# A change to a kernel

A Trainium2 kernel in raw Bass. Each change is traced through the code before it is run; then its result is given, and at the end why.

## The inputs

From the reference program:

~~~python
D_MODEL = 1024
BATCH = 1
SEQ = 256
DEPTH = 2
D_MIX = D_MODEL
GROUP_W = D_MIX // 4
MLA_HEADS = 4
MLA_NOPE = 64
MLA_ROPE = 32
MLA_V = GROUP_W // MLA_HEADS
MLA_Q_LORA = 192
MLA_KV_LORA = 128
ML_HEADS = 4
ML_DH = GROUP_W // ML_HEADS
ML_CHUNK = 64
SC_CH = GROUP_W
SC_WIDTH = 3
DF_HEADS = 4
DF_V = GROUP_W // DF_HEADS
DF_DK = DF_V // 2
Q_BLOCK = 128
ROPE_THETA = 10000.0
N_EXPERTS = 16
N_GROUPS = 4
E_PER_GROUP = N_EXPERTS // N_GROUPS
TOPK_GROUPS = 1
TOP_K = 2
D_EXPERT = 256
DN_ALPHA = (2 * DEPTH) ** 0.25
DN_BETA = (8 * DEPTH) ** -0.25
LN_EPS = 1e-5
RMS_EPS = 1e-6
IN_SIZES = (
    MLA_Q_LORA, MLA_KV_LORA, MLA_ROPE,
    GROUP_W, GROUP_W, GROUP_W, ML_HEADS, ML_HEADS, GROUP_W,
    SC_CH, SC_CH, SC_CH,
    2 * DF_HEADS * DF_DK, 2 * DF_HEADS * DF_DK, DF_HEADS * DF_V,
)
IN_COLS = sum(IN_SIZES)
kernel_name = "hybrid_mla_mlstm_conv_diffattn_grouped_moe"
_drawn_inputs = setup_inputs
def setup_inputs(seed: int = 0) -> dict:
    key = jax.random.key(seed)
    ks = iter(jax.random.split(key, 32))
    f32 = jnp.float32
    L = DEPTH
    def nrm(shape, scale):
        return jax.random.normal(next(ks), shape, f32) * scale
    def gain(shape):
        return 1.0 + nrm(shape, 0.02)
    return {
        "x": nrm((BATCH, SEQ, D_MODEL), 1.0),
        "c": nrm((BATCH, D_MODEL), 1.0),
        "w_ada": nrm((L, D_MODEL, 6 * D_MODEL), 0.5 * D_MODEL ** -0.5),
        "b_ada": nrm((L, 6 * D_MODEL), 0.02),
        "w_in": nrm((L, D_MODEL, IN_COLS), D_MODEL ** -0.5),
        "mla_g_q": gain((L, MLA_Q_LORA)),
        "mla_g_kv": gain((L, MLA_KV_LORA)),
        "mla_w_uq": nrm((L, MLA_Q_LORA, MLA_HEADS * (MLA_NOPE + MLA_ROPE)), MLA_Q_LORA ** -0.5),
        "mla_w_ukv": nrm((L, MLA_KV_LORA, MLA_HEADS * (MLA_NOPE + MLA_V)), MLA_KV_LORA ** -0.5),
        "ml_b_i": nrm((L, ML_HEADS), 0.1),
        "ml_b_f": jnp.linspace(3.0, 6.0, ML_HEADS, dtype=f32)[None, :] + nrm((L, ML_HEADS), 0.1),
        "sc_w": nrm((L, SC_WIDTH, SC_CH), SC_WIDTH ** -0.5),
        "df_lq1": nrm((L, DF_DK), 0.1),
        "df_lk1": nrm((L, DF_DK), 0.1),
        "df_lq2": nrm((L, DF_DK), 0.1),
        "df_lk2": nrm((L, DF_DK), 0.1),
        "df_g": gain((L, DF_V)),
        "w_out": nrm((L, D_MIX, D_MODEL), DN_BETA * D_MIX ** -0.5),
        "ln1_g": gain((L, D_MODEL)),
        "ln1_b": nrm((L, D_MODEL), 0.02),
        "w_router": nrm((D_MODEL, N_EXPERTS), D_MODEL ** -0.5),
        "b_router": nrm((N_EXPERTS,), 0.01),
        "w1": nrm((L, N_EXPERTS, D_MODEL, D_EXPERT), D_MODEL ** -0.5),
        "w3": nrm((L, N_EXPERTS, D_MODEL, D_EXPERT), D_MODEL ** -0.5),
        "w2": nrm((L, N_EXPERTS, D_EXPERT, D_MODEL), DN_BETA * D_EXPERT ** -0.5),
        "ln2_g": gain((L, D_MODEL)),
        "ln2_b": nrm((L, D_MODEL), 0.02),
    }
def setup_inputs(seed=0):
    import zlib
    import numpy as np
    out = dict(_drawn_inputs(seed))
    spreads = {}
    factors = {'mla_g_q': 8.0,
     'mla_g_kv': 8.0,
     'mla_w_uq': 2.813,
     'ml_b_i': 3.382,
     'df_lq1': 5.457,
     'df_lk1': 4.554,
     'df_lq2': 8.0,
     'df_lk2': 6.02,
     'df_g': 8.0}
    for name, (base, spread) in spreads.items():
        noise = np.random.default_rng([zlib.crc32(name.encode()), seed]).standard_normal(out[name].shape)
        drawn = base * np.exp(spread * noise) if base else spread * noise
        out[name] = __import__('jax').numpy.asarray(drawn.astype(out[name].dtype))
    for name, factor in factors.items():
        out[name] = (out[name] * factor).astype(out[name].dtype)
    return out
~~~

## The kernel

This version passes the check below. Parts that the changes do not touch are left out, as marked.

~~~python
import math
from contextlib import ExitStack
import concourse.bass as bass
import numpy as np
from concourse import mybir
F32 = mybir.dt.float32
F32R = mybir.dt.float32r
BF16 = mybir.dt.bfloat16
I32 = mybir.dt.int32
ENG = mybir.EngineType
ALU = mybir.AluOpType
ACT = mybir.ActivationFunctionType
AX = mybir.AxisListType
P = 128
D = 1024
S = 256
NT = S // P
KC = D // P
DEPTH = 2
Q_LORA, KV_LORA, ROPE, NOPE = 192, 128, 32, 64
QK = NOPE + ROPE
NH = 4
DV = 64
DK = 32
GW = 256
N_EXP, N_GRP = 16, 4
F_EXP = 256
ALPHA = (2 * DEPTH) ** 0.25
LN_EPS = 1e-5
RMS_EPS = 1e-6
NEG = -1e30
W_IN_TILES = [(0, 256, "a"), (256, 96, "a2"), (2152, 256, "dq"), (2408, 256, "dk"), (2664, 256, "dv"),
              (1120, 264, "gates_o"), (864, 256, "mv"), (352, 256, "mq"), (608, 256, "mk"),
              (1384, 256, "cb"), (1640, 256, "cc"), (1896, 256, "ch")]
NW_IN = len(W_IN_TILES)
W_WIDTH = 264
W_SLOTS = 4
W_HI = 3
W_OUT_TILES = 4
W_TILES = NW_IN + W_OUT_TILES
E_SLOTS = 6
E_WORDS = KC * F_EXP
ADA_W = 1024
ADA_SLOTS = 3
ADA_COLS = 6 * D
ADA_TILES = KC * ADA_COLS // ADA_W
ADA_FIRST = KC * 2 * D // ADA_W
ADA_BETWEEN = {n: range(2 * (n - 1), 2 * n if n < NW_IN - 1 else ADA_TILES - ADA_FIRST) for n in range(1, NW_IN)}
ADA_AHEAD = 4
ADA_LATE = 2 * KC - 2 * ADA_AHEAD
COUNTS = 64
CAP = P
MOE_WORDS = (N_GRP * KC * CAP, N_GRP * D, 2 * S, 2 * S, 2 * S, 2 * S)
N_ARENA = 11080
C_GQ, C_GKV, C_DFG, C_L, C_BI, C_BF, C_SC = 0, 192, 320, 384, 512, 513, 514
N_CUR = 520
K_COS, K_SIN, K_PRIO, K_LI = 0, 2 * ROPE, 4 * ROPE, 4 * ROPE + N_EXP
K_IOTA = K_LI + 2 * DEPTH
N_CONST = K_IOTA + P
def lambda_init(l):
    return 0.8 - 0.6 * math.exp(-0.3 * l)
# ... lines 62 to 81 left out
def build(nc, a, out):
    ctx = ExitStack()
    with ctx:
        def sb(name, shape, dt=F32):
            return ctx.enter_context(nc.sbuf_tensor(name, shape, dt))
        def sem(name):
            return ctx.enter_context(nc.semaphore(name))
        bank = [ctx.enter_context(nc.psum_tensor(f"bank{i}", [P, 512], F32)) for i in range(8)]
# ... lines 90 to 94 left out
        sb("stretch", [P, (gate_at + u_bytes - nc.sbuf_base + 31) // 4 + 1])
        def at(name, shape, offset, dt=F32):
            return nc.alloc_sbuf_tensor_at(name, shape, dt, offset=offset)
        w_ring = [at(f"w_ring{i}", [P, KC, W_WIDTH], w_at + i * w_bytes) for i in range(W_SLOTS)]
# ... lines 99 to 113 left out
        zeros_bf = sb("zeros_bf", [P, 512], BF16)
        ones = sb("ones", [P, P])
# ... lines 116 to 120 left out
        mcol = sb("mcol", [P, 2, 2, KC])
# ... lines 122 to 128 left out
        def attention_buffer(*dims):
            lo = arena_used[0]
            arena_used[0] += math.prod(dims)
            flat = arena[:, lo:arena_used[0]]
            if len(dims) == 1:
                return flat
            names = "abc"[:len(dims)]
            return flat.rearrange(f"p ({' '.join(names)}) -> p {' '.join(names)}", **dict(zip(names, dims)))
# ... lines 137 to 195 left out
        def pair_rows(ap, n):
            return ap.unsqueeze(2).to_broadcast([P, ap.shape[1], n])
# ... lines 198 to 223 left out
        def lsem(name):
            s = sem(name)
            layer_sems.append(s)
            return s
# ... lines 228 to 230 left out
        mod_cols, mcol_ready = lsem("mod_cols"), lsem("mcol_ready")
        var_ready, rstd_ready, xn_ready = lsem("var_ready"), lsem("rstd_ready"), lsem("xn_ready")
        xt_done, ut_act, ut_dve = lsem("xt_done"), lsem("ut_act"), lsem("ut_dve")
        hi_ready, lo_ready, u_split = lsem("hi_ready"), lsem("lo_ready"), lsem("u_split")
        z_done, z_out = lsem("z_done"), lsem("z_out")
# ... lines 236 to 243 left out
        rows_g, rows_g_out, cols2 = lsem("rows_g"), lsem("rows_g_out"), lsem("cols2")
        s_done, max_ready, p_act, p_dve = lsem("s_done"), lsem("max_ready"), lsem("p_act"), lsem("p_dve")
# ... lines 246 to 264 left out
        NMAP = 16
        def end_of_layer(eng, l):
            eng.drain().then_inc(layer_fin, 1)
            eng.wait_ge(layer_go, l + 2)
# ... lines 269 to 274 left out
            def load_ada(l, k, m, slot, nth):
                sp.wait_ge(ada_free, nth + 1)
                sp.dma_start(ada_ring[slot][:], ada[l, k, :, m * ADA_W:(m + 1) * ADA_W]).then_inc(ada_in_sem[slot], 16)
            def load_w(l, n):
                sp.wait_ge(w_free, l * W_TILES + n + 1)
                if n < NW_IN:
                    c0, width, _ = W_IN_TILES[n]
                    src = a["w_in"].rearrange("l (p k) n -> l p k n", k=KC)[l, :, :, c0:c0 + width]
                else:
                    width = D // W_OUT_TILES
                    c0 = (n - NW_IN) * width
                    src = a["w_out"].rearrange("l (k p) n -> l p k n", p=P)[l, :, :, c0:c0 + width]
                sp.dma_start(w_ring[n % W_SLOTS][:, :, 0:width], src).then_inc(w_in_sem[n % W_SLOTS], 16)
# ... lines 288 to 295 left out
            def load_expert(l, i, j):
                e = 2 * i + j
                sp.wait_ge(up_free, l * N_EXP + e + 1)
                for q, name in enumerate(("w1", "w3")):
                    sp.dma_start(e_ring[3 * j + q][:].rearrange("p (k f) -> p k f", k=KC),
                                 a[name].rearrange("l e (p k) f -> l e p k f", k=KC)[l, e]).then_inc(
                        e_in_sem[3 * j + q], 16)
                sp.wait_ge(down_free, l * N_EXP + e + 1)
                sp.dma_start(e_ring[3 * j + 2][:].rearrange("p (c n) -> p c n", c=2),
                             a["w2"].rearrange("l e (c p) n -> l e p c n", p=P)[l, e]).then_inc(
                    e_in_sem[3 * j + 2], 16)
            def load_next_ada(l, k, half):
                after = nc.s_assert_within(l + 1, 1, DEPTH - 1)
                for m in range(3 * half, 3 * half + 3):
                    load_ada(after, k, m, m % ADA_SLOTS, (l + 1) * ADA_TILES + 6 * k + m)
# ... lines 311 to 336 left out
        def _(pool):
            nc.gpsimd.memset(mod_acc[:, 0:2 * D], 0.0).then_inc(acc_zero, 1)
            nc.gpsimd.memset(mod_acc[:, 2 * D:], 0.0).then_inc(acc_zero, 1)
            nc.gpsimd.memset(ones_bf[:], 1.0).then_inc(setup, 1)
            nc.gpsimd.memset(ones[:], 1.0).then_inc(setup, 1)
            nc.gpsimd.memset(zeros_bf[:], 0.0).then_inc(setup, 1)
            nc.gpsimd.memset(ones_s[:], 1.0)
            nc.gpsimd.memset(neg_half[:], -0.5).then_inc(setup, 1)
            nc.gpsimd.sem_inc(layer_go, 1)
            pool.wait_ge(setup, 4)
            def root(n, cols):
                pool.wait_ge(var_ready, n)
                nc.gpsimd.tensor_tensor(rstd[:, cols], var[:, cols], neg_half[:, cols], ALU.pow).then_inc(rstd_ready, 1)
            def entry_root(n, t):
                pool.wait_ge(entry_var, n)
                nc.gpsimd.tensor_tensor(rstd[:, t:t + 1], var[:, t:t + 1], neg_half[:, t:t + 1],
                                        ALU.pow).then_inc(entry_rstd, 1)
            for t in range(NT):
                entry_root(t + 1, t)
            with pool.Fori(0, DEPTH) as l:
                for n in range(NW_IN):
                    pool.wait_ge(hi_ready, n + 1)
                    cols = (slice(None), slice(None), slice(0, W_IN_TILES[n][1]))
                    nc.gpsimd.tensor_tensor(w_lo[n % W_SLOTS][cols], w_ring[n % W_SLOTS][cols],
                                            w_hi[n % W_HI][:].bitcast(F32)[cols], ALU.subtract).then_inc(lo_ready, 1)
                    if n == 5:
                        root(1, slice(0, 4))
# ... lines 364 to 380 left out
        def _(act):
# ... lines 382 to 387 left out
            def high_part(l, n):
                act.wait_ge(w_in_sem[n % W_SLOTS], 16 * (l * (W_TILES // W_SLOTS) + n // W_SLOTS + 1))
                if n >= W_HI:
                    act.wait_ge(z_done, 2 * (n - W_HI) + 2)
                width = W_IN_TILES[n][1]
                nc.scalar.activation(w_hi[n % W_HI][:, :, 0:width], w_ring[n % W_SLOTS][:, :, 0:width],
                                     ACT.Copy).then_inc(hi_ready, 1)
            def evict_x(first_bank, cols):
                for t in range(NT):
                    for k in range(KC if t == 0 else KC // 2):
                        act.wait_ge(xt_done, (cols * NT + t) * KC + 4 * (k // 4) + 4)
                        act.wait_ge(mcol_ready, cols + 1)
                        c0 = (k % 4) * P
                        for dst in ((u_raw, u_hi) if cols == 0 else (uT,)):
                            ins = nc.scalar.activation(dst[:, k, t * P:(t + 1) * P],
                                                       bank[first_bank + 2 * t + k // 4][:, c0:c0 + P], ACT.Identity,
                                                       bias=mcol[:, cols, 0, k:k + 1], scale=mcol[:, cols, 1, k:k + 1])
                        ins.then_inc(ut_act, 1)
            with act.Fori(0, DEPTH) as l:
                high_part(l, 0)
# ... lines 408 to 410 left out
                def param(dst, src):
                    act.dma_start(dst, src).then_inc(small_in, 16)
                def row_param(c0, name, n):
                    param(cur[:, c0:c0 + n], a[name][bass.ds(l, 1), :].to_broadcast([P, n]))
                row_param(C_GQ, "mla_g_q", Q_LORA)
# ... lines 416 to 428 left out
                def ln_load(row, name):
                    act.dma_start(ln_gb[:, row, :], a[name][bass.ds(l, 1), :].to_broadcast([P, D])).then_inc(ln_in, 16)
# ... lines 431 to 437 left out
                def latents_out():
                    act.wait_ge(lat_t, 1)
                    nc.scalar.activation(pT0, bank[0][:, :], ACT.Copy).then_inc(lat_act, 1)
                def log_gates():
                    act.wait_ge(f_ready, 1)
                    nc.scalar.activation(rows[:, 1, :], rows[:, 1, :], ACT.Exp).then_inc(ac, 1)
                    act.wait_ge(ac, 1)
                    nc.scalar.activation(rows[:, 1, :], rows[:, 1, :], ACT.Ln, bias=1.0).then_inc(lf_ready, 1)
                def queries_out():
                    for t in range(NT):
                        act.wait_ge(proj_done, t + 1)
                        nc.scalar.activation(qf[:, t, :], bank[3 if t == 0 else 1][:, 0:NH * QK], ACT.Copy,
                                             scale=QK ** -0.5).then_inc(q_out, 1)
                def d_out_all():
                    for t in range(NT):
                        act.wait_ge(d_t, t + 1)
                        nc.scalar.activation(dT[:, :, t * P:(t + 1) * P],
                                             bank[t][:, :].rearrange("p (b s) -> p b s", b=4), ACT.Copy).then_inc(d_out, 1)
                for n, (_, width, kind) in enumerate(W_IN_TILES):
                    for half in range(2):
# ... lines 458 to 460 left out
                        if kind == "gates_o":
                            nc.scalar.activation(zG[:, half, :], src[:, 0:8], ACT.Copy)
                            nc.scalar.activation(sig_o[:, half, :], src[:, 8:264], ACT.Sigmoid).then_inc(z_out, 1)
                        else:
                            dst, scale = dest[kind](half)
                            nc.scalar.activation(dst, src[:, 0:width], ACT.Copy, scale=scale).then_inc(z_out, 1)
                    if n + W_HI < NW_IN:
                        high_part(l, n + W_HI)
# ... lines 469 to 489 left out
                for m in range(NMAP):
# ... lines 491 to 497 left out
                    if m < 12:
# ... lines 499 to 504 left out
                        nc.scalar.activation(prob[:, m % 3, P:384], src[:, P:384], ACT.Exp, bias=nmax[:, m, 1:2],
                                             accum_out=ssum[:, m, 1:2]).then_inc(p_act, 1)
                    else:
                        h = m - 12
# ... lines 509 to 511 left out
                        if h >= 2:
                            act.wait_ge(p_dve, h - 1)
                        nc.scalar.activation(decay[:, h % 2, 0:P], src[:, 0:P], ACT.Exp, bias=nr_em[:, 0, 0, h:h + 1])
                        nc.scalar.activation(decay[:, h % 2, P:384], src[:, P:384], ACT.Exp,
# ... lines 516 to 533 left out
                with act.If(crowded < 1):
                    for k in range(KC):
                        act.wait_ge(sorted_done, k + 1)
                        nc.scalar.activation(uTs[:, k, :], bank[k][:, :], ACT.Identity, bias=mcol[:, 1, 0, k:k + 1],
                                             scale=mcol[:, 1, 1, k:k + 1]).then_inc(us_act, 1)
                    def silu_out(g, j):
                        act.wait_ge(h_done, 4 * g + j + 1)
                        act.wait_ge(h_ready, 4 * g + j + 1)
                        nc.scalar.activation(silu[:, j % 2, :], bank[j % 2][:, 0:S], ACT.Silu).then_inc(silu_done, 1)
                    def group_out(g):
                        act.wait_ge(yg_done, g + 2)
                        nc.scalar.activation(yg[:, g, 0:512], bank[4][:, :], ACT.Copy).then_inc(yg_act, 1)
# ... lines 546 to 571 left out
        def _(dve):
            nc.vector.sem_inc(ada_free, ADA_SLOTS)
            V = nc.vector
            chain = [0]
            def link(ins):
                chain[0] += 1
                ins.then_inc(v, 1)
                dve.wait_ge(v, chain[0])
            def ada_step(slot, slot_round, k_col, m):
                dve.wait_ge(ada_in_sem[slot], 16 * slot_round)
                part = mod_acc[:, m * ADA_W:(m + 1) * ADA_W]
                V.scalar_tensor_tensor(out=part, in0=ada_ring[slot][:], scalar=k_col, in1=part,
                                       op0=ALU.mult, op1=ALU.add).then_inc(ada_free, 1)
            dve.wait_ge(ident_in, 16)
            V.tensor_copy(im_bf[:], ident_mask[:]).then_inc(im_ready, 1)
            V.tensor_scalar(before_bf[:], ident_mask[:, P:], 0.0, None, ALU.is_lt).then_inc(im_ready, 1)
            dve.wait_ge(x_in, 16)
            def statistics(t, half):
                V.bn_stats(st[:, t, half, :], x_sb[:, t, half * 512:(half + 1) * 512]).then_inc(v, 1)
                chain[0] += 1
            def variance(t):
                dve.wait_ge(v, chain[0])
                link(V.bn_aggr(mv[:, t, :], st[:, t, :, :].rearrange("p a b -> p (a b)")))
                V.tensor_scalar(var[:, t:t + 1], mv[:, t, 1:2], LN_EPS, None, ALU.add).then_inc(var_ready, 1)
            def normalise(t):
                return V.tensor_scalar(xn[:, t, :], x_sb[:, t, :], mv[:, t, 0:1], rstd[:, t:t + 1], ALU.subtract, ALU.mult)
            def evict_x(first_bank, cols):
                t = 1
                for k in range(KC // 2, KC):
                    dve.wait_ge(xt_done, (cols * NT + t + 1) * KC)
                    c0 = (k % 4) * P
                    for dst in ((u_raw, u_hi) if cols == 0 else (uT,)):
                        ins = V.tensor_scalar(dst[:, k, t * P:(t + 1) * P], bank[first_bank + 2 * t + k // 4][:, c0:c0 + P],
                                              mcol[:, cols, 1, k:k + 1], mcol[:, cols, 0, k:k + 1], ALU.mult, ALU.add)
                    ins.then_inc(ut_dve, 1)
            def mod_columns(cols, b):
                V.tensor_copy(mcol[:, cols, 0, :], bank[b][:, 0:KC])
                V.tensor_scalar(mcol[:, cols, 1, :], bank[b][:, KC:2 * KC], 1.0, None, ALU.add).then_inc(mcol_ready, 1)
                dve.wait_ge(mcol_ready, cols + 1)
            def rotate(src, dst, heads, dst_heads=None):
                n = NT * heads * ROPE
                h = ROPE // 2
                def table(c0, lo, hi):
                    return const[:, c0:c0 + NT * ROPE].rearrange("p (t r) -> p t r", t=NT)[:, :, lo:hi].unsqueeze(2).to_broadcast(
                        [P, NT, heads, hi - lo])
                r1 = t1[:, 0:n].rearrange("p (t h r) -> p t h r", t=NT, h=heads)
                r2 = t2[:, 0:n].rearrange("p (t h r) -> p t h r", t=NT, h=heads)
                V.tensor_tensor(r1, src, table(K_COS, 0, ROPE), ALU.mult)
                V.tensor_tensor(r2[:, :, :, 0:h], src[:, :, :, h:ROPE], table(K_SIN, 0, h), ALU.mult)
                link(V.tensor_tensor(r2[:, :, :, h:ROPE], src[:, :, :, 0:h], table(K_SIN, h, ROPE), ALU.mult))
                if dst_heads:
                    r1 = r1.to_broadcast([P, NT, dst_heads, ROPE])
                    r2 = r2.to_broadcast([P, NT, dst_heads, ROPE])
                return V.tensor_tensor(dst, r1, r2, ALU.add)
# ... lines 626 to 640 left out
            def entry_variance(t, done):
                for half in range(2):
                    V.bn_stats(st[:, t, half, :], x_sb[:, t, half * 512:(half + 1) * 512]).then_inc(entry_chain, 1)
                dve.wait_ge(entry_chain, done + 2)
                nc.vector.sem_inc(tick, 1)
                V.bn_aggr(mv[:, t, :], st[:, t, :, :].rearrange("p a b -> p (a b)")).then_inc(entry_chain, 1)
                dve.wait_ge(entry_chain, done + 3)
                V.tensor_scalar(var[:, t:t + 1], mv[:, t, 1:2], LN_EPS, None, ALU.add).then_inc(entry_var, 1)
            for t in range(NT):
                entry_variance(t, 3 * t)
# ... lines 651 to 653 left out
            with dve.Fori(0, DEPTH) as l:
# ... lines 655 to 659 left out
                        if n >= 2:
                            dve.wait_ge(ada_free, ADA_SLOTS + n - 1)
                        ada_step(n % ADA_SLOTS, n // ADA_SLOTS + 1, c_col[:, n // 2:n // 2 + 1], n % 2)
                dve.drain().then_inc(acc_first, 1)
                dve.wait_ge(mod_cols, 1)
                mod_columns(0, 7)
                def low_part(t):
                    cols = (slice(None), slice(None), slice(t * P, (t + 1) * P))
                    V.tensor_tensor(u_lo[cols], u_raw[cols], u_hi[:].bitcast(F32)[cols], ALU.subtract).then_inc(u_split, 1)
                dve.wait_ge(ut_act, KC)
                low_part(0)
                evict_x(0, 0)
                dve.wait_ge(ut_act, KC + KC // 2)
                dve.wait_ge(ut_dve, KC // 2)
                low_part(1)
                def ada_rest(lo, hi):
                    with dve.If(l < 1):
                        if lo == 0:
                            dve.wait_ge(acc_bias_rest, 16)
                            nc.vector.sem_inc(tick, 1)
                        for q in range(lo, hi):
                            n = ADA_FIRST + q
                            if q >= 4:
                                dve.wait_ge(ada_free, ADA_SLOTS + n - 3)
                            ada_step(n % ADA_SLOTS, n // ADA_SLOTS + 1, c_col[:, q // 4:q // 4 + 1], 2 + q % 4)
# ... lines 685 to 687 left out
                dve.wait_ge(small_in, 16 * 14 * (l + 1))
                dve.wait_ge(z_out, 4)
                for t in range(NT):
                    for q, (c0, n) in enumerate(((0, Q_LORA), (Q_LORA, KV_LORA))):
# ... lines 692 to 712 left out
                ins.then_inc(lam_dots, 1)
                dve.wait_ge(z_out, 8)
                dve.wait_ge(v, chain[0])
                qk = zD[:, :, 0:512].rearrange("p t (h r) -> p t h r", h=16)
# ... lines 717 to 730 left out
                link(V.tensor_tensor_scan(rows[:, 3, :], ones_row, rows[:, 1, :], 0.0, ALU.mult, ALU.max))
                V.tensor_tensor(rows[:, 2, :], rows[:, 2, :], rows[:, 3, :], ALU.add).then_inc(rows_ready, 1)
                ada_rest(20, 23)
                for t in range(NT):
                    dve.wait_ge(proj_done, 3 + t)
                    V.tensor_copy(kvn[:, t, :], bank[0 if t == 0 else 2][:, :]).then_inc(kv_out, 1)
                dve.wait_ge(kv_out, NT)
                for t in range(NT):
# ... lines 739 to 744 left out
                ada_rest(23, 26)
                dve.wait_ge(z_out, 24)
                dve.wait_ge(z_done, 24)
                V.memset(cuT[:, :, 0:2], 0.0)
# ... lines 749 to 777 left out
                def latent_y():
                    dve.wait_ge(p_act, NH)
                    link(V.reciprocal(ssum[:, 0:NH, :], ssum[:, 0:NH, :]))
                    dve.wait_ge(pv_done, NH)
                    for t in range(NT):
                        ins = V.tensor_tensor(yN[:, t, 0:GW].rearrange("p (h d) -> p h d", h=NH),
                                              bank[6][:, t * GW:(t + 1) * GW].rearrange("p (h d) -> p h d", h=NH),
                                              pair_rows(ssum[:, 0:NH, t], DV), ALU.mult)
                    ins.then_inc(y_ready, 1)
                def diff_y():
                    r = ssum[:, 4:12, :]
                    dve.wait_ge(p_act, 12)
                    link(V.reciprocal(r, r))
                    odd = r.rearrange("p (h two) t -> p h two t", two=2)[:, :, 1, :]
# ... lines 792 to 804 left out
                    link(V.tensor_reduce(rt[:, 0:8], sq, AX.X, ALU.add))
                    V.tensor_scalar(var[:, 0:8], rt[:, 0:8], 1.0 / DV, RMS_EPS, ALU.mult, ALU.add).then_inc(var_ready, 1)
                    dve.wait_ge(rstd_ready, 2)
                    link(V.tensor_tensor(od, od, pair_rows(rstd[:, 0:8], DV), ALU.mult))
# ... lines 809 to 825 left out
                for m in range(NMAP + 2):
# ... lines 827 to 833 left out
                    elif m < NMAP:
# ... lines 835 to 838 left out
                        for t, (lo, hi) in enumerate(((0, P), (P, 384))):
                            ins = V.tensor_tensor_reduce(out=prob[:, m % 3, lo:hi], in0=bank[2 * (h % 2) + 1][:, lo:hi],
                                                         in1=decay[:, h % 2, lo:hi], scale=1.0, scalar=0.0, op0=ALU.mult,
                                                         op1=ALU.add, accum_out=den[:, t, h:h + 1])
                        ins.then_inc(p_dve, 1)
                    if m >= 2:
                        w = m - 2
# ... lines 846 to 851 left out
                    if m == 12 + 2:
                        diff_y()
                dve.wait_ge(p_dve, NH)
                mlstm_y()
                def next_ada(k, half):
                    base = (l + 1) * ADA_TILES + 6 * k
                    for m in range(3 * half, 3 * half + 3):
                        dve.wait_ge(ada_free, base + (ADA_SLOTS + m - 5))
                        ada_step(m % ADA_SLOTS, (l + 1) * (ADA_TILES // ADA_SLOTS) + 2 * k + half + 1,
                                 c_col[:, k:k + 1] if isinstance(k, int) else c_col[:, bass.ds(k, 1)], m)
# ... lines 862 to 866 left out
                def mix_wait(t, half):
                    dve.wait_ge(mix_done, 4 * t + 2 * half + 2)
                for t in range(NT):
                    link(post_norm(t, 0, mix_wait, 3 + 2 * t, lambda: dve.wait_ge(ln_in, 64 * l + 32)))
                    for half in range(2):
                        statistics(t, half)
                    variance(t)
                    dve.wait_ge(rstd_ready, 4 + 2 * t)
                    normalise(t).then_inc(xn_ready, 1)
                    if t == NT - 1:
                        nc.vector.sem_inc(ln1_used, 1)
                evict_x(4, 1)
                sel = rt[:, 0:32]
                selt = sel.rearrange("p (t e) -> p t e", t=NT)
                selg = sel.rearrange("p (g e) -> p g e", e=4)
                pair = rt[:, 32:80].rearrange("p (g e) -> p g e", e=6)
                gs, gm, ge = rt[:, 80:88], rt[:, 88:90], rt[:, 90:98]
                gst, get = gs.rearrange("p (t g) -> p t g", t=NT), ge.rearrange("p (t g) -> p t g", t=NT)
                ms = rt[:, 98:130]
                one = [rt[:, 130:162], rt[:, 162:194]]
                mx, q1 = rt[:, 194:196], rt[:, 196:198]
# ... lines 888 to 891 left out
                def te(ap):
                    return ap.rearrange("p (t e) -> p t e", t=NT)
# ... lines 894 to 909 left out
                link(V.tensor_tensor(earlier, bank[0][:, COUNTS:COUNTS + 8], grp, ALU.mult))
                V.tensor_scalar(path[0:1, 0:1], most[0:1, :], float(CAP), None, ALU.is_gt).then_inc(path_ready, 1)
                link(V.tensor_reduce(rank, earlier.rearrange("p (t g) -> p t g", t=NT), AX.X, ALU.add))
                def choose_experts():
# ... lines 914 to 927 left out
                def ada_while_sorting():
                    with dve.If(l < DEPTH - 1):
                        for b in range(ADA_AHEAD, 2 * ADA_AHEAD):
                            next_ada(b // 2, b % 2)
# ... lines 932 to 943 left out
                    def gate_move(g, j):
                        for t in range(NT):
                            ins = V.tensor_scalar(gmove[:, j % 2, t * CAP:(t + 1) * CAP],
                                                  to_slot[:, t, g * CAP:(g + 1) * CAP] if isinstance(g, int) else
                                                  to_slot[:, t, bass.ds(g * CAP, CAP)],
                                                  gates[:, t, bass.ds(4 * g + j, 1)], None, ALU.mult)
                        ins.then_inc(diag_ready, 1)
                    def hidden(g, j):
                        done = 4 * g + j + 1
                        dve.wait_ge(silu_done, done)
                        dve.wait_ge(g_ready, done)
                        gate = bank[2][:, (j % 2) * CAP:(j % 2 + 1) * CAP].unsqueeze(1).to_broadcast([P, 2, CAP])
                        V.tensor_tensor(sgate[:, j % 2, :].rearrange("p (c n) -> p c n", c=2),
                                        silu[:, j % 2, :].rearrange("p (c n) -> p c n", c=2), gate,
                                        ALU.mult).then_inc(sg_done, 1)
                        dve.wait_ge(sg_done, done)
                        dve.wait_ge(h_done, done)
                        V.tensor_tensor(hT[:, j % 2, :], sgate[:, j % 2, :], bank[j % 2][:, S:2 * S],
                                        ALU.mult).then_inc(h_ready, 1)
                    def group_out(g):
                        dve.wait_ge(yg_done, g + 2)
                        V.tensor_copy(yg[:, g, 512:1024], bank[5][:, :]).then_inc(yg_dve, 1)
# ... lines 966 to 972 left out
                    def group(g, with_ada):
                        for j in range(4):
                            hidden(g, j)
                            if j < 2:
                                gate_move(g, j + 2)
                            else:
                                gate_move(g + 1, j - 2)
                            if with_ada:
                                with dve.If(l < DEPTH - 1):
                                    next_ada(2 * g + (ADA_AHEAD + j // 2), j % 2)
                        group_out(g)
# ... lines 984 to 1028 left out
        def _(pe):
# ... lines 1030 to 1034 left out
            pe.wait_ge(ident_in, 16)
            owed = []
            def then_free(mm):
                if owed:
                    mm.then_inc(owed.pop(), 1)
                return mm
            def mod_col(b, section, j):
                for k in range(KC):
                    cols = mod_acc[:, section * D + k:section * D + k + KC * (P - 1) + 1:KC]
                    mm = pe.matmul(bank[b][:, j * KC + k:j * KC + k + 1], cols, ones[:, 0:1], start=True, stop=True)
                return mm
            def turn_x(first_bank, t):
                for k in range(KC):
                    c0 = (k % 4) * P
                    pe.transpose(bank[first_bank + 2 * t + k // 4][:, c0:c0 + P], xn[:, t, k:k + KC * (P - 1) + 1:KC],
                                 ident).then_inc(xt_done, 1)
            def w_step(l, n, half):
                kind, width = W_IN_TILES[n][2], W_IN_TILES[n][1]
                step = 2 * n + half
# ... lines 1054 to 1059 left out
                if step >= 4:
                    pe.wait_ge(z_out, step - 3)
                if step < 2:
                    pe.wait_ge(u_split, step + 1)
# ... lines 1064 to 1077 left out
            def turn_latents():
                pe.wait_ge(lat_ready, 1)
                for t in range(NT):
                    then_free(pe.transpose(bank[0][:, t * P:(t + 1) * P], zA[:, t, 0:P], ident))
                    mm = pe.transpose(bank[0][:, S + t * P:S + (t + 1) * P], zA[:, t, Q_LORA:Q_LORA + KV_LORA], ident)
                mm.then_inc(lat_t, 1)
                for t in range(NT):
                    mm = pe.transpose(bank[1][0:Q_LORA - P, t * P:(t + 1) * P], zA[:, t, P:Q_LORA], ident)
                mm.then_inc(lat_t, 1)
            def turn_gates():
                pe.wait_ge(z_out, 12)
                for q in range(2):
                    for t in range(NT):
                        mm = pe.transpose(bank[2][0:NH, q * S + t * P:q * S + (t + 1) * P], zG[:, t, q * NH:(q + 1) * NH], ident)
                mm.then_inc(gate_t, 1)
            def project_latents():
                pe.wait_ge(lat_act, 1)
                pe.wait_ge(lat_dve, 1)
                for t in range(NT):
                    dst = bank[3 if t == 0 else 1][:, 0:NH * QK]
                    then_free(pe.matmul(dst, pT0[:, t * P:(t + 1) * P], uq[:], start=True, stop=False))
                    pe.matmul(dst, pT1[:, t * P:(t + 1) * P], uq_b[:], start=False, stop=True).then_inc(proj_done, 1)
                for t in range(NT):
                    if t == 1:
                        pe.wait_ge(rows_ready, 1)
                    pe.matmul(bank[0 if t == 0 else 2][:, :], pT0[:, S + t * P:S + (t + 1) * P], ukv[:], start=True,
                              stop=True).then_inc(proj_done, 1)
            def turn_diff():
                pe.wait_ge(d_roped, 1)
                for t in range(NT):
                    if t == 0:
                        pe.wait_ge(kv_out, 1)
                    else:
                        pe.wait_ge(q_out, 2)
                    for b in range(4):
                        if b == 1:
                            then_free(mm)
                        mm = pe.transpose(bank[t][:, b * P:(b + 1) * P], zD[:, t, b * P:(b + 1) * P], ident)
                    mm.then_inc(d_t, 1)
            def turn_rows():
                pe.wait_ge(q_out, 1)
                for q, row in enumerate((3, 2)):
                    for t in range(NT):
                        mm = pe.transpose(bank[3][:, q * 8 + t * NH:q * 8 + (t + 1) * NH], rows[:, row, t * P:(t + 1) * P],
                                          ident[0:NH, 0:NH])
                mm.then_inc(rows_t, 1)
            def turn_qk():
                pe.wait_ge(qk_ready, 1)
                pe.wait_ge(kv_out, 2)
                pe.wait_ge(rows_out, 1)
                pe.wait_ge(d_out, 2)
                for q, src in enumerate((qf, kf)):
                    for t in range(NT):
                        dst = bank[2 + t if q == 0 else t]
                        for h in range(NH):
                            mm = pe.transpose(dst[0:QK, h * P:(h + 1) * P], src[:, t, h * QK:(h + 1) * QK], ident)
                        mm.then_inc(qk_t, 1)
            def gate_rows():
                pe.wait_ge(acc_rest, 1)
                for g, section in enumerate((2, 5)):
                    for half in range(2):
                        pe.wait_ge(z_out, 24)
                        c0 = section * D + half * 512
                        pe.matmul(bank[4 + 2 * g + half][:, :], ones[:], mod_acc[:, c0:c0 + 512], start=True,
                                  stop=True).then_inc(rows_g, 1)
            def columns_2():
                pe.wait_ge(acc_rest, 1)
                pe.wait_ge(qT_out, 2)
                mod_col(3, 3, 0)
                mod_col(3, 4, 1).then_inc(cols2, 1)
            def scores(m):
                if m < 4:
                    q, k = qfT[:, m, :], kfT[:, m, :]
                    dst = bank[m % 4]
                    if m == 0:
                        pe.wait_ge(qT_out, 2)
                        pe.wait_ge(kT_out, 2)
                    if m == 3:
                        pe.wait_ge(mcol_ready, 2)
                elif m < 12:
                    j = m - 4
                    r = slice(DK * (j % 4), DK * (j % 4) + DK)
                    q, k = dT[r, j // 4, :], dT[r, 2 + j // 4, :]
                    dst = bank[j % 4]
                    pe.wait_ge(p_act, m - 3)
                else:
                    h = m - 12
                    r = slice(DV * (h % 2), DV * (h % 2) + DV)
                    q, k = mqT[r, h // 2, :], mkT[r, h // 2, :]
                    dst = bank[2 * (h % 2) + 1]
                    if h < 2:
                        pe.wait_ge(p_act, 10 + 2 * h)
                    else:
                        pe.wait_ge(p_dve, h - 1)
                    log_decay = bank[2 * (h % 2)]
                    sel = head_sel[:, h * P:(h + 1) * P]
                    pe.matmul(log_decay[:, 0:P], sel, rows[:, 1, 0:P], start=True, stop=False)
                    pe.matmul(log_decay[:, 0:P], ident_bf, mask_bf, start=False, stop=True)
                    pe.matmul(log_decay[:, P:384], sel, rows[:, 1, :], start=True, stop=False)
                    pe.matmul(log_decay[:, 256:384], ident_bf, mask_bf, start=False, stop=True)
                    pe.matmul(dst[:, 0:P], q[:, 0:P], k[:, 0:P], start=True, stop=True)
                    return pe.matmul(dst[:, P:384], q[:, P:S], k, start=True, stop=True)
                pe.matmul(dst[:, 0:P], q[:, 0:P], k[:, 0:P], start=True, stop=False)
                pe.matmul(dst[:, 0:P], ident_bf, mask_bf, start=False, stop=True)
                pe.matmul(dst[:, P:384], q[:, P:S], k, start=True, stop=False)
                return pe.matmul(dst[:, 256:384], ident_bf, mask_bf, start=False, stop=True)
            def turn_probs(m):
                pe.wait_ge(p_act if m < 12 else p_dve, m + 1 if m < 12 else m - 11)
                if m >= 2:
                    pe.wait_ge(pt_out, m - 1)
                if m < 2:
                    pe.wait_ge(rows_g_out, 2)
                for b in range(3):
                    mm = pe.transpose(bank[4 + m % 2][:, b * P:(b + 1) * P], prob[:, m % 3, b * P:(b + 1) * P], ident)
                mm.then_inc(pt_done, 1)
            def values(m):
                pe.wait_ge(pt_out, m + 1)
                pT = probT[:, m % 2, :]
                if m < 4:
                    v_ = [kvn[:, t, m * 2 * DV + DV:(m + 1) * 2 * DV] for t in range(NT)]
                    dst = [bank[6][:, t * GW + m * DV:t * GW + (m + 1) * DV] for t in range(NT)]
                    if m == 0:
# ... lines 1200 to 1215 left out
            def turn_y(n):
                c0 = (0, 512, 256)[n]
                pe.wait_ge(y_ready, n + 1)
                if n == 0:
                    pe.wait_ge(pt_out, NMAP)
                for c in range(2):
                    for t in range(NT):
                        mm = pe.transpose(bank[4 + n][:, c * S + t * P:c * S + (t + 1) * P],
                                          yN[:, t, c0 + c * P:c0 + (c + 1) * P], ident)
                mm.then_inc(y_t, 1)
            def w_out_step(l, t, s):
# ... lines 1227 to 1230 left out
                if t == 0 and s == 0:
                    pe.wait_ge(conv_ready, 1)
                    pe.wait_ge(y_out_act, 3)
                    pe.wait_ge(p_act, 12)
                    pe.wait_ge(p_dve, NH)
                for k in range(KC):
                    mm = pe.matmul(bank[2 * t + s // 2][:, (s % 2) * 256:(s % 2 + 1) * 256], uT[:, k, t * P:(t + 1) * P],
                                   w[:, k, 0:256], start=(k == 0), stop=(k == KC - 1))
                    if k == 0:
                        then_free(mm)
                mm.then_inc(mix_done, 1)
                if t == NT - 1:
                    owed.append(w_free)
            def router(t):
                for k in range(KC):
                    if t == 0:
                        pe.wait_ge(ut_act, KC + KC // 2 + k + 1)
                    elif k == 0:
                        pe.wait_ge(ut_act, 2 * (KC + KC // 2))
                        pe.wait_ge(ut_dve, KC)
                    mm = pe.matmul(bank[0][:, t * N_EXP:(t + 1) * N_EXP], uT[:, k, t * P:(t + 1) * P], w_rt[:, k, :],
                                   start=(k == 0), stop=(k == KC - 1))
                    if k == 0:
                        then_free(mm)
                return mm
            def expert_up(l, i, s):
                j, c = s // 2, s % 2
                if c == 0:
                    for q in range(2):
# ... lines 1260 to 1269 left out
            def expert_gate(i, j):
                pe.wait_ge(diag_ready, 2 * i + j + 1)
                pe.matmul(bank[6 + j][:, 0:S], ones[:], gmove[:, j, :], start=True, stop=True).then_inc(g_ready, 1)
            def expert_down(l, i, s):
                j, c = s // 2, s % 2
# ... lines 1275 to 1277 left out
                w = e_ring[3 * j + 2][:].rearrange("p (c n) -> p c n", c=2)
                for t in range(NT):
                    for half in range(2):
                        mm = pe.matmul(bank[2 * t + half][:, :], hT[:, c, t * P:(t + 1) * P],
                                       w[:, c, half * 512:(half + 1) * 512], start=False, stop=False, skip_group_check=True)
                        if c == 0 and t == 0 and half == 0:
                            mm.then_inc(up_free, 1)
                if c == 1:
                    mm.then_inc(down_free, 1)
            def bracket(start):
                for b in range(4):
                    mm = pe.matmul(bank[b][:, :], zeros_bf[:, 0:P], zeros_bf[:], start=start, stop=not start,
                                   skip_group_check=True)
                    if not start:
                        mm.then_inc(moe_done, 1)
            def count_tokens():
                pe.wait_ge(group_ready, 1)
                pe.matmul(bank[0][:, COUNTS + 0:COUNTS + 4], before_bf[:], group_bf[:, 0, :], start=True, stop=True)
                pe.matmul(bank[0][:, COUNTS + 4:COUNTS + 8], before_bf[:], group_bf[:, 1, :], start=True, stop=False)
                pe.matmul(bank[0][:, COUNTS + 4:COUNTS + 8], ones_bf[:], group_bf[:, 0, :], start=False, stop=True)
                pe.matmul(bank[0][:, COUNTS + 8:COUNTS + 12], ones_bf[:], group_bf[:, 0, :], start=True, stop=False)
                pe.matmul(bank[0][:, COUNTS + 8:COUNTS + 12], ones_bf[:], group_bf[:, 1, :], start=False, stop=True).then_inc(ranks, 1)
            def sort_tokens():
                pe.wait_ge(to_slot_ready, 1)
                for k in range(KC):
                    for t in range(NT):
                        mm = pe.matmul(bank[k][:, :], xn[:, t, k:k + KC * (P - 1) + 1:KC], to_slot[:, t, :],
                                       start=(t == 0), stop=(t == NT - 1))
                    mm.then_inc(sorted_done, 1)
# ... lines 1307 to 1322 left out
            def turn_back():
                for t in range(NT):
                    for g in range(N_GRP):
                        mm = pe.transpose(bank[6 + t][:, g * CAP:(g + 1) * CAP], to_slot[:, t, g * CAP:(g + 1) * CAP], ident)
                    mm.then_inc(turned_back, 1)
            def group_gate(g, j):
                pe.wait_ge(diag_ready, 4 * g + j + 1)
                for t in range(NT):
                    mm = pe.matmul(bank[2][:, (j % 2) * CAP:(j % 2 + 1) * CAP], ones[:], gmove[:, j % 2, t * CAP:(t + 1) * CAP],
                                   start=(t == 0), stop=(t == NT - 1))
                    if t == 0 and j == 0:
                        mm.then_inc(yg_done, 1)
                mm.then_inc(g_ready, 1)
            def group_down(l, g, j, last=False):
# ... lines 1337 to 1342 left out
                for half in range(2):
                    for c in range(2):
# ... lines 1345 to 1347 left out
                        if last and half == 0 and c == 0:
                            mm.then_inc(up_free, 1)
                mm.then_inc(yg_done if last else down_free, 1)
            def scatter():
                pe.wait_ge(from_act, 1)
# ... lines 1353 to 1355 left out
                def put(t, half, g):
                    return pe.matmul(bank[2 * t + half][:, :], from_slot[:, t, g * CAP:(g + 1) * CAP],
                                     yg[:, g, half * 512:(half + 1) * 512], start=(g == 0), stop=(g == N_GRP - 1))
# ... lines 1359 to 1367 left out
            with pe.Fori(0, DEPTH) as l:
# ... lines 1369 to 1374 left out
                for n in range(NW_IN):
                    for half in range(2):
                        if n == 1 and half == 1:
                            pe.wait_ge(mcol_ready, 1)
                        w_step(l, n, half)
                    if n == 7:
                        turn_latents()
                        turn_gates()
                    if n == 9:
                        project_latents()
                    if n == 11:
                        turn_diff()
                        turn_rows()
                with pe.If(l > 0):
                    gate_rows()
                turn_qk()
                for m in range(NMAP + 3):
                    if m < NMAP:
                        scores(m).then_inc(s_done, 1)
                    if m == 2:
                        with pe.If(l < 1):
                            gate_rows()
                        columns_2()
                    if 2 <= m < NMAP + 2:
                        turn_probs(m - 2)
                    if m >= 3:
                        values(m - 3)
                for n in range(3):
                    turn_y(n)
                for t in range(NT):
                    for s in range(W_OUT_TILES):
                        w_out_step(l, t, s)
                for t in range(NT):
                    pe.wait_ge(xn_ready, t + 1)
                    turn_x(4, t)
                    router(t).then_inc(logits, 1)
                count_tokens()
                pe.wait_ge(path_ready, 1)
                crowded = nc.values_load(path[0:1, 0:1], engines=[ENG.PE], min_val=0, max_val=1)
                last = N_EXP // 2 - 1
                with pe.If(crowded < 1):
                    sort_tokens()
                    group_up(l, 0, 0, first=True)
                    turn_back()
                    with pe.Fori(0, N_GRP - 1) as g:
                        for j in range(4):
                            group_gate(g, j)
# ... lines 1422 to 1452 left out
_INS = ["x", "c", "w_ada", "b_ada", "w_in", "mla_g_q", "mla_g_kv", "mla_w_uq", "mla_w_ukv", "ml_b_i", "ml_b_f",
        "sc_w", "df_lq1", "df_lk1", "df_lq2", "df_lk2", "df_g", "w_out", "ln1_g", "ln1_b", "w_router", "b_router",
        "w1", "w3", "w2", "ln2_g", "ln2_b"]
def kernel(**inputs):
# ... lines 1457 to 1462 left out
    for name, arr in arrays.items():
        aps[name[3:]] = nc.dram_tensor(name, arr.shape, mybir.dt.from_np(arr.dtype), kind="ExternalInput").ap()
    out = nc.dram_tensor("out_0", (1, S, D), F32, kind="ExternalOutput").ap()
# ... lines 1466 to 1469 left out
~~~

## The check

Each version is built for the chip and then run in the instruction-level simulator with its race detector on. The run must end, and the outputs must be finite and agree with the reference within bounds. A version can fail by a data race, a semaphore race, a deadlock, NaN or inf, wrong values, a read of memory that it has not written, or a refusal by the build. The simulator fills memory that was never written with NaN and refuses most reads of bytes that still belong to an earlier tile.

## Change 1, to the kernel above

~~~diff
--- before.py
+++ after.py
@@ -1182,11 +1182,12 @@
                 pe.matmul(dst[:, P:384], q[:, P:S], k, start=True, stop=False)
                 return pe.matmul(dst[:, 256:384], ident_bf, mask_bf, start=False, stop=True)
             def turn_probs(m):
-                pe.wait_ge(p_act if m < 12 else p_dve, m + 1 if m < 12 else m - 11)
                 if m >= 2:
                     pe.wait_ge(pt_out, m - 1)
                 if m < 2:
                     pe.wait_ge(rows_g_out, 2)
+                keep_warm(bank[4 + m % 2][:, 384:512], 0)
+                pe.wait_ge(p_act if m < 12 else p_dve, m + 1 if m < 12 else m - 11)
                 for b in range(3):
                     mm = pe.transpose(bank[4 + m % 2][:, b * P:(b + 1) * P], prob[:, m % 3, b * P:(b + 1) * P], ident)
                 mm.then_inc(pt_done, 1)
@@ -1284,6 +1285,9 @@
                             mm.then_inc(up_free, 1)
                 if c == 1:
                     mm.then_inc(down_free, 1)
+            def keep_warm(dst, n):
+                for _ in range(n):
+                    pe.matmul(dst, zeros_bf[:, 0:P], zeros_bf[:, 0:dst.shape[1]], start=True, stop=True)
             def bracket(start):
                 for b in range(4):
                     mm = pe.matmul(bank[b][:, :], zeros_bf[:, 0:P], zeros_bf[:], start=start, stop=not start,
@@ -1385,13 +1389,17 @@
                     if n == 11:
                         turn_diff()
                         turn_rows()
+                pe.wait_ge(z_out, 21)
+                keep_warm(bank[4][:, :], 0)
                 with pe.If(l > 0):
                     gate_rows()
                 turn_qk()
+                keep_warm(bank[4][:, :], 6)
                 for m in range(NMAP + 3):
                     if m < NMAP:
                         scores(m).then_inc(s_done, 1)
                     if m == 2:
+                        keep_warm(bank[4][:, :], 4)
                         with pe.If(l < 1):
                             gate_rows()
                         columns_2()
@@ -1408,7 +1416,9 @@
                     pe.wait_ge(xn_ready, t + 1)
                     turn_x(4, t)
                     router(t).then_inc(logits, 1)
+                    keep_warm(bank[(6, 1)[t]][:, :], 0)
                 count_tokens()
+                keep_warm(bank[1][:, :], 0)
                 pe.wait_ge(path_ready, 1)
                 crowded = nc.values_load(path[0:1, 0:1], engines=[ENG.PE], min_val=0, max_val=1)
                 last = N_EXP // 2 - 1
~~~

### Trace

1. Hunks in diff order.
 - `turn_probs`: the `p_act`/`p_dve` wait moves below the `pt_out` and `rows_g_out` waits, with `keep_warm(bank[4 + m % 2][:, 384:512], 0)` between.
 - New helper `keep_warm(dst, n)`: n matmuls of `zeros_bf`, start and stop both true.
 - After the input steps: `pe.wait_ge(z_out, 21)` and a count of 0 on bank 4.
 - After `turn_qk()`: six matmuls over all of bank 4.
 - At `m == 2`: four matmuls over bank 4, before the conditional `gate_rows()`.
 - After `router` and `count_tokens`: counts of 0 on banks 6 and 1.

2. `range(0)` emits nothing, so four of the six call sites add no instruction. The live additions are the six matmuls, the four matmuls and the `z_out` wait, plus the wait reordering.

3. Does the helper exist when it is called? `turn_probs` names it in its body and runs only inside the layer loop, after `def keep_warm`. Operands: `zeros_bf[:, 0:P]` is [128,128] BF16, the moving part is [128,512], and the output is one 2 KiB F32 bank. This matches the operand shapes of `bracket`, and 512 columns is the one-bank limit.

4. Who writes `zeros_bf` before PE reads it? Pool memsets it, then executes `pool.wait_ge(setup, 4)` before `entry_root`. The entry rstd leads to the normalised rows, whose transposes, evictions and `z_out` precede this point. The bytes are therefore written, and the chain orders them.

5. Can the moved wait in `turn_probs` deadlock? At m=0 PE waits for `rows_g_out` 2 and then `p_act` 1; at m=7 `pt_out` 6 and then `p_act` 8; at m=15 `pt_out` 14 and then `p_dve` 4. PE does nothing live between them, so the conjunction of conditions is unchanged before the transposes. Order of waits alone changes nothing.

6. Can `z_out` reach 21? Twelve tiles with two halves give 24 increments per layer, as `gate_rows` itself waits for 24. Steps 0 to 23 are already issued on PE, so ACT can evict them. The wait is satisfiable. The bank used by each step is in the left-out part of `w_step`; the `step - 3` wait implies a rotation of four banks, with step 20 the last user of its slot, which fits 21.

7. What does bank 4 hold when the six matmuls run? At l=0, `If(l > 0)` is skipped, and `gate_rows` follows the four matmuls at m=2. The zeros are written first, and `gate_rows` then writes bank 4 with start=True. TensorE matmuls complete in program order, so no gate value is lost in layer 0.

8. At l=1, `gate_rows()` runs before `turn_qk()`. With g=0, half=0 it executes `pe.matmul(bank[4 + 2 * g + half][:, :], ones[:], mod_acc[:, c0:c0 + 512]...)` with `rows_g` incremented to 1: the first 512 columns of section 2 now sit in bank 4. A later eviction must read them and increment `rows_g_out`; its lines are left out, but the original `if m < 2: pe.wait_ge(rows_g_out, 2)` guards the first reuse of banks 4 and 5 by `turn_probs`.

9. Is anything between `gate_rows` and the six matmuls waiting for that eviction? PE waits in `turn_qk` for `qk_ready` 1, `kv_out` 2, `rows_out` 1 and `d_out` 2. None is `rows_g_out`. Could one imply it? In layer 0 all four must be reached before `gate_rows` is issued at m=2, so unconditional producers of them cannot sit behind a `rows_g` wait. The same holds for `qT_out` and `kT_out`, needed by `scores(0)`. A conditional early eviction in the left-out lines could alter this; no printed line shows one.

10. So in layer 1 PE may write zeros over bank 4 before the evicting engine reads it. The four matmuls at m=2 repeat this: `If(l < 1)` does not rewrite the bank in layer 1, and `turn_probs(0)`, with its `rows_g_out` wait, comes after them. The Trainium skill's PSUM page states that a TensorE write and a ScalarE or VectorE read on one bank and quadrant collide and must be semaphore-guarded. `start=True` also overwrites the data, so a late reader would get a zero gate.

11. Remaining places: the zero-count calls on banks 6 and 1 are inert. The eviction after `rows_g` still gets its increments, so the race does not itself stall the kernel.

12. Weighing: wrong values would follow if the zeros land first, but the unordered pair exists in layer 1 on every schedule, so the race detector should meet it first. The forecast is a data race on bank 4 between the `keep_warm` matmuls after `turn_qk()` and the eviction of the gate rows, subject to the left-out eviction code.

Verdict before the run: it fails with a data race (chance of passing: 7 in 100).

### Result

The version failed with a data race.

~~~text
PsumBankConflict: PSUM bank conflict (core 0): Activation READ(bank4) and the earlier PE WRITE(bank4) both use PSUM bank 4, partitions 0-31, and nothing orders them: the earlier instruction is PE instruction #2289 and engine Activation is only synchronized with PE instructions through #2281.
Prior Instruction I-3710 :  PE Matmult out=[dt.float32@bank4_set:[[512, 128], [1, 512]]] in=[dt.bfloat16@zeros_bf_set:[[512, 128], [1, 512]], dt.bfloat16@zeros_bf_set:[[512, 128], [1, 128]]] start_tensor_calc=True stop_tensor_calc=True tile_size=(128, 128) tile_position=(0, 0) 
Current Instruction I-1030 : ACT Activation wait:S[rows_g]>=1 out=[dt.float32@gate_row_68_set:[[2048, 128], [1, 512]]] in=[dt.float32@bank4_set:[[512, 128], [1, 512]], 0, 1, 0] func=ActivationFunctionType.Copy  update:S[rows_g_out]++1
~~~

## Trying a fix

Step 10 found it: Activation's bank4 READ waits on rows_g>=1, yet nothing orders it against PE #2289, beyond its #2281. Both warming bursts need a bank outside layer 1's live gate rows; bank 3 is idle from qT_out 2 until columns_2, and avoids waiting on rows_g_out.

~~~diff
--- before.py
+++ after.py
@@ -1395,10 +1395,11 @@
                     gate_rows()
                 turn_qk()
-                keep_warm(bank[4][:, :], 6)
+                pe.wait_ge(qT_out, 2)
+                keep_warm(bank[3][:, :], 6)
                 for m in range(NMAP + 3):
                     if m < NMAP:
                         scores(m).then_inc(s_done, 1)
                     if m == 2:
-                        keep_warm(bank[4][:, :], 4)
+                        keep_warm(bank[3][:, :], 4)
                         with pe.If(l < 1):
                             gate_rows()
~~~

Gate rows in bank 4 now stay intact until turn_probs has waited for rows_g_out. The added qT_out wait cannot deadlock, since scores(0) waits for the same count next. Bank 3 holds no live result at either burst: scores 0 to 2 use banks 0 to 2, and columns_2 rewrites the columns it needs. The left-out query eviction is the risk: qT_out 2 likely covers bank 3, as columns_2 assumes. Chance of passing: 88 in 100.

The patched version passed the check.

The run confirms that the order which the check asks for is there; the patched version was not run on a chip. The patch cures the fault and keeps both bursts. It gives up warming during the wait for `qT_out` 2. "Both warming bursts need a bank outside" is too strong: the first could also run before layer 1's `gate_rows()`. That `qT_out` 2 frees bank 3 was a guess at left-out eviction lines. The run tested both edits together.

## Why change 1 failed

The rule that decides the case is in the message and in the Trainium skill's PSUM page: unordered accesses of one bank and quadrant by two engines conflict. Before the change, PE's next write of the bank was in `turn_probs(0)`, behind its wait for `rows_g_out` 2.

A chip could be harmed: where the two accesses overlap in time, the page reports a collision error and wrong read data, and `start=True` zeros overwrite the gate row if they land before the read (not run).

The trace in hindsight. The forecast of a data race on bank 4 was right. Step 10 decided it, following steps 8 and 9. Step 12 names the matmuls "after `turn_qk()`". The message met the other burst, the four matmuls at `m == 2`: from #2281 to #2289 are the four matmuls of `scores(2)` and these four, and step 10 covered them. Step 6 rested on the left-out part of `w_step` for its bank rotation, and steps 8 and 9 on the left-out eviction. The result settles what that eviction is: an Activation copy of bank 4 that waits for `rows_g` 1 and increments `rows_g_out`. The patched version passed with both bursts on bank 3.

To carry over. When filler matmuls are added to a PSUM bank that holds a result, check on each branch of each layer whether the result is written before them, and whether PE waits for its reader's semaphore first.
